# A change to a kernel

A Trainium2 kernel in Tile. Each change is traced through the code before it is run; then its result is given, and at the end why.

## The inputs

From the reference program:

~~~python
D_MODEL = 1024
BATCH = 1
SEQ = 1024
DEPTH = 1
GRID_W = 64
CTX_LEN = 256
LRU_WIDTH = 1280
LRU_BLOCKS = 16
LRU_BLOCK = LRU_WIDTH // LRU_BLOCKS
LRU_CONV = 4
LRU_C = 8.0
RWKV_HEAD = 64
RWKV_WIDTH = 1024
RWKV_HEADS = RWKV_WIDTH // RWKV_HEAD
LORA_W = 64
LORA_A = 64
LORA_G = 160
RWKV_IN = 3 * RWKV_WIDTH + 2 * LORA_W + 2 * LORA_A + LORA_G
N_IN = 2 * LRU_WIDTH + RWKV_IN + 2 * D_MODEL
D_FF = ((8 * D_MODEL // 3 + 255) // 256) * 256
RMS_EPS = 1e-6
GN_EPS = 64e-5
L2_EPS = 1e-12
kernel_name = 'hybrid_rglru_rwkv7_prefix_block'
~~~

The reference program's inputs, by name, type and shape:

~~~text
x: float32 [1, 1024, 1024]
c: float32 [1, 1024]
ctx: float32 [1, 256, 1024]
c_ctx: float32 [1024]
norm_mix_g: float32 [1, 1024]
norm_ffn_g: float32 [1, 1024]
w_mod: float32 [1, 1024, 6144]
b_mod: float32 [1, 6144]
w_in: float32 [1, 1024, 8096]
lru_conv_w: float32 [1, 2, 4, 1280]
lru_conv_b: float32 [1, 2, 1280]
lru_wa: float32 [1, 2, 16, 80, 80]
lru_ba: float32 [1, 2, 1280]
lru_wx: float32 [1, 2, 16, 80, 80]
lru_bx: float32 [1, 2, 1280]
lru_lambda: float32 [1, 2, 1280]
w_o_lru: float32 [1, 1280, 1024]
rwkv_mu: float32 [1, 2, 3488]
rwkv_w0: float32 [1, 2, 1024]
rwkv_w2: float32 [1, 2, 64, 1024]
rwkv_a0: float32 [1, 2, 1024]
rwkv_a2: float32 [1, 2, 64, 1024]
rwkv_g2: float32 [1, 160, 1024]
rwkv_k_k: float32 [1, 1024]
rwkv_k_a: float32 [1, 1024]
rwkv_r_k: float32 [1, 16, 64]
rwkv_ln_g: float32 [1, 1024]
rwkv_ln_b: float32 [1, 1024]
w_o_rwkv: float32 [1, 1024, 1024]
w_out: float32 [1, 1024, 1024]
w_ffn_in: float32 [1, 1024, 5632]
w_ffn_out: float32 [1, 2816, 1024]
norm_final_g: float32 [1024]
~~~

## The kernel

This version passes the check below. Parts that the changes do not touch are left out, as marked.

~~~python
import math
from contextlib import ExitStack
import concourse.bass as bass
import concourse.tile as tile
from concourse import mybir
from concourse._compat import with_exitstack
F32 = mybir.dt.float32
F32R = mybir.dt.float32r
AF = mybir.ActivationFunctionType
ALU = mybir.AluOpType
AX = mybir.AxisListType
PSUM = bass.MemoryType.PSUM
DRAM = bass.MemoryType.DRAM
P = 128
D = 1024
KD = D // P
SEQ = 1024
CTX = 256
T = SEQ + CTX
GRID_W = 64
ROWS = SEQ // GRID_W
LRU = 1280
LBLK = 16
LB = 80
NH = 16
NU = 2 * NH
NSTEP = T // 32
DFF = 2816
KF = DFF // P
# ... lines 30 to 32 left out
RMS_EPS = 1e-6
GN_EPS = 64e-5
L2_EPS = 1e-12
SEGS = ((0, 512), (512, 512), (1024, 256))
UX0, UY0, R0, K0, V0, WD0, AD0, GD0, GL0, GR0 = 0, 10, 20, 28, 36, 44, 45, 46, 47, 55
NOSYNC = mybir.DependencyInfo(mybir.DependencyClass.NoSync, mybir.DependencyReason.DATA)
class Ctx:
    act_last = None
    def act(self, *a, **b):
        ins = self.nc.scalar.activation(*a, **b).ins
        if self.act_last is not None:
            self.tc.add_manual_dep(ins, self.act_last, NOSYNC, reason="table order")
        self.act_last = ins.name
def bcast(ap, axis, n):
    a = ap.unsqueeze(axis)
    shape = list(a.shape)
    shape[axis] = n
    return a.to_broadcast(shape)
def split(nc, hi, lo, src, eng=None):
    nc.scalar.copy(hi, src)
    (eng or nc.vector).tensor_tensor(lo, src, hi.bitcast(F32), ALU.subtract)
def load_split(k, src, n, tag):
    nc = k.nc
    raw = k.wpool.tile([P, n], F32, name="wraw_" + tag, tag="wraw", bufs=k.wbufs[0])
    nc.sync.dma_start(raw, src)
    hi = k.wpool.tile([P, n], F32R, name="whi_" + tag, tag="whi", bufs=k.wbufs[1])
    lo = k.wpool.tile([P, n], F32R, name="wlo_" + tag, tag="wlo", bufs=k.wbufs[1])
    split(nc, hi, lo, raw)
    return hi, lo
def mm3(nc, out, wh, wl, xh, xl, first, last):
    nc.tensor.matmul(out, wh, xh, start=first, stop=False)
    nc.tensor.matmul(out, wh, xl, start=False, stop=False)
    nc.tensor.matmul(out, wl, xh, start=False, stop=last)
def rstd_all(k, pool, psum, src, n, tag, bufs=2):
    nc = k.nc
    sq = pool.tile([P, KD, n], F32, name="sq_" + tag, tag="sq", bufs=bufs)
    nc.scalar.activation(sq, src, AF.Square)
    ss = psum.tile([P, 512], F32, name="ss_" + tag, tag="ss", bufs=k.ssbufs)
    for kk in range(KD):
        nc.tensor.matmul(ss[:, 0:n], k.ones, sq[:, kk], start=(kk == 0), stop=(kk == KD - 1))
    rt = pool.tile([P, n], F32, name="rt_" + tag, tag="rt", bufs=2)
    nc.scalar.activation(rt, ss[:, 0:n], AF.Sqrt, bias=k.eps_rms, scale=1.0 / D)
    rs = pool.tile([P, n], F32, name="rs_" + tag, tag="rstd", bufs=5)
    nc.vector.reciprocal(rs, rt)
    return rs
def modulated(k, pool, src, rs, n, gs, sh, hi, lo, tag):
    nc = k.nc
    for kk in range(KD):
        t = pool(kk) if callable(pool) else pool.tile([P, n], F32, name=f"mt_{tag}_{kk}", tag="mt", bufs=4)
        nc.vector.scalar_tensor_tensor(t, src[:, kk], gs[:, kk:kk + 1], rs, ALU.mult, ALU.mult)
        nc.scalar.activation(hi[:, kk], t, AF.Identity, bias=sh[:, kk:kk + 1])
        nc.vector.scalar_tensor_tensor(lo[:, kk], t, sh[:, kk:kk + 1], hi[:, kk].bitcast(F32), ALU.add, ALU.subtract)
def adaln_pe(k, pool, psum, t, cs):
    nc = k.nc
    wm = pool.tile([P, 2, D], F32, name=f"wm{t}", tag="wm", bufs=2)
    nc.sync.dma_start(wm, k.A["w_mod"][t:t + 2].rearrange("t p f -> p t f"))
    ps = psum.tile([P, 2, 2], F32, name=f"psmod{t}", tag="psmod", bufs=2)
    for i in range(2):
        for kk in range(KD):
            nc.tensor.matmul(ps[:, i], wm[:, i, kk * P:(kk + 1) * P], k.csil[:, kk], start=(kk == 0), stop=(kk == KD - 1))
    nc.vector.tensor_tensor(k.modv[:, t:t + 2], ps, bcast(k.bmod[:, t:t + 2], 2, 2), ALU.add)
def adaln_dve(k, pool, csb, t, cs, n=2):
    nc = k.nc
    wm = pool.tile([P, n, D], F32, name=f"wmt{t}", tag="wmt", bufs=2 if n > 1 else 1)
    nc.sync.dma_start(wm, k.A["w_modT"][t - 8:t - 8 + n].rearrange("t p f -> p t f"))
    for i in range(n):
        for c in cs:
            scr = wm[:, i]
            if c < len(cs) - 1:
                scr = pool.tile([P, D], F32, name=f"scr{t}_{i}_{c}", tag="scr", bufs=1)
            nc.vector.scalar_tensor_tensor(scr, wm[:, i], 1.0, csb[:, c], ALU.mult, ALU.mult, accum_out=k.modv[:, t + i, c:c + 1])
    for c in cs:
        nc.vector.tensor_tensor(k.modv[:, t:t + n, c], k.modv[:, t:t + n, c], k.bmod[:, t:t + n], ALU.add)
def silu_rows(k, pool, n):
    csb = pool.tile([P, n, D], F32, name="csb")
    k.nc.sync.dma_start(csb, bcast(k.A["c_rows"][0:n], 0, P))
    k.nc.scalar.activation(csb, csb, AF.Silu)
    return csb
def small(k, name, shape, pool=None):
    t = (pool or k.cpool).tile(shape, F32, name="c_" + name)
    k.nc.sync.dma_start(t, k.A[name])
    return t
def phase0(k):
# ... lines 116 to 122 left out
    k.ones = k.cpool.tile([P, P], F32, name="ones")
    nc.gpsimd.memset(k.ones, 1.0)
    k.eps_rms = k.cpool.tile([P, 1], F32, name="eps_rms")
    nc.gpsimd.memset(k.eps_rms, RMS_EPS)
    k.eps_gn = k.cpool.tile([P, 1], F32, name="eps_gn")
    nc.gpsimd.memset(k.eps_gn, GN_EPS)
    k.csil = k.cpool.tile([P, KD, 2], F32, name="csil")
    nc.scalar.activation(k.csil, cc, AF.Silu)
    k.modv = k.cpool.tile([P, 48, 2], F32, name="modv")
def phase0_h(k):
    nc, A = k.nc, k.A
    with k.tc.tile_pool(name="p0", bufs=1) as pool, k.tc.tile_pool(name="ps0", bufs=1, space=PSUM) as ps:
        csb = silu_rows(k, pool, 2)
        xs, rs = [], []
        for s in range(5):
            xt = pool.tile([P, KD, 256], F32, name=f"xt{s}")
# ... lines 139 to 145 left out
        gs = k.cpool.tile([P, 2, KD], F32, name="gs_mix")
        sh = k.cpool.tile([P, 2, KD], F32, name="sh_mix")
# ... lines 148 to 153 left out
def inproj(k, m, ps, has_ctx, mt=P, src=None):
    nc = k.nc
    src = k.A["w_in"][m] if src is None else src
    outs = [(ps.tile([P, 512], F32, name=f"pin{m}_{c}", tag="in", bufs=k.inbufs)[0:mt, 0:w], c, w) for c, w in SEGS[0:3 if has_ctx else 2]]
    for f in range(2):
        n = KD // 2 * mt
        raw = k.wpool.tile([P, n], F32, name=f"wraw{m}_{f}", tag="wraw", bufs=2)
        nc.sync.dma_start(raw, src[:, f * n:(f + 1) * n])
        hi = k.wpool.tile([P, n], F32R, name=f"whi{m}_{f}", tag="whi", bufs=2)
        lo = k.wpool.tile([P, n], F32R, name=f"wlo{m}_{f}", tag="wlo", bufs=2)
# ... lines 164 to 170 left out
def phase_ux(k):
    nc = k.nc
    k.inbufs = 3
    with k.tc.tile_pool(name="pux", bufs=1) as pool, k.tc.tile_pool(name="psux", bufs=2, space=PSUM) as ps, \
            k.tc.tile_pool(name="pl1", bufs=1) as k.lpool1, k.tc.tile_pool(name="plru", bufs=4) as lp:
# ... lines 176 to 179 left out
        for m in range(10):
            outs = inproj(k, UX0 + m, ps, True)
            u = pool.tile([P, T], F32, name=f"ux{m}", tag="ux")
# ... lines 183 to 201 left out
        for _ in bg:
            pass
NFILL = 12
def plain(k, pool, ps, start=0):
    jobs = [(UY0 + i, k.uy_d, i) for i in range(10)]
    jobs += [(GL0 + i, k.gl_d, i) for i in range(8)] + [(GR0 + i, k.gr_d, i) for i in range(8)]
    for m, dst, i in jobs[start:]:
        for o, c, w in inproj(k, m, ps, False):
            u = pool.tile([P, 512], F32, name=f"ev{m}_{c}", tag="ev", bufs=1)
            k.nc.scalar.copy(u, o)
            k.nc.sync.dma_start(dst[i * P:(i + 1) * P, c:c + w], u)
        yield
def prio_next(k, g, off):
    with k.tc.high_priority(offset=off):
        next(g, None)
def lru_consts(k):
# ... lines 218 to 224 left out
    w = [k.lpool1.tile(n, F32, name=f"lt{i}") for i in range(5)]
# ... lines 226 to 238 left out
    k.cpos = k.lpool1.tile(n, F32, name="cpos")
    nc.vector.scalar_tensor_tensor(k.cpos, p, 2.0, ab, ALU.mult, ALU.add)
    nc.vector.tensor_scalar(k.cpos, k.cpos, 8.0, None, ALU.mult)
    k.cneg = k.lpool1.tile(n, F32, name="cneg")
    nc.vector.tensor_scalar(k.cneg, k.cpos, -1.0, None, ALU.mult)
UPAD = 3 + CTX + 3 + SEQ + 3
UQ = CTX + 3 + SEQ
LGB = (3, 4, 4, 6)
def lru_blocks(k, pool, ps):
    nc = k.nc
    ups = [k.lpool1.tile([LB, UPAD], F32, name=f"upad{i}") for i in range(2)]
# ... lines 250 to 253 left out
    def load(n):
        up = ups[n % 2]
        rows = slice(n * LB, (n + 1) * LB)
        nc.sync.dma_start(up[:, 3:3 + CTX], k.ux_d[rows, SEQ:T])
        nc.sync.dma_start(up[:, 6 + CTX:6 + CTX + SEQ], k.ux_d[rows, 0:SEQ])
        gw = pool.tile([LB, 2, 2, LB], F32, name=f"gw{n}", tag="gw", bufs=2)
        nc.sync.dma_start(gw, k.A["lru_w"][n])
        return up, gw
    def conv(n):
        up, gw = load(n)
        out = []
        for d in range(2):
            xc = pool.tile([LB, UQ], F32, name=f"lxc{n}_{d}", tag="lxc", bufs=LGB[3])
            tap = lambda j: up[:, j:j + UQ] if d == 0 else up[:, 6 - j:6 - j + UQ]
            nc.scalar.activation(xc, tap(3), AF.Identity, bias=k.lcb[:, n, d:d + 1], scale=k.lcw[:, n, d, 3:4])
            for j in range(3):
                nc.vector.scalar_tensor_tensor(xc, tap(j), k.lcw[:, n, d, j:j + 1], xc, ALU.mult, ALU.add)
            out.append([xc, gw])
        return out
    k.act_last = None
    act = k.act
    prev = None
    nxt = conv(0)
    yield
    for n in range(LBLK + 1):
        cur, nxt = nxt, None
        if n + 1 < LBLK:
            nxt = conv(n + 1)
            yield
        if n < LBLK:
            gw = cur[0][1]
            sc = lambda v, d: v[:, n, d:d + 1]
            st = lambda nm, d, b: pool.tile([LB, UQ], F32, name=f"{nm}{n}_{d}", tag=nm, bufs=b)
            cur = [[cur[d][0], st("lg0", d, LGB[0]), st("lg1", d, LGB[1]), st("la", d, LGB[2])] for d in range(2)]
            for d in range(2):
                for g in range(2):
                    t = cur[d][1 + g]
                    for o, w in ((0, 1024), (1024, UQ - 1024)):
                        pg = ps.tile([LB, 1024], F32, name=f"pg{n}_{d}_{g}_{o}", tag="pg", bufs=2)
# ... lines 293 to 328 left out
def shift(k, pool, outs, m, mt, tag, bufs=1):
    nc = k.nc
    n = T if len(outs) == 3 else SEQ
    z = pool.tile([mt, n], F32, name=f"z{m}", tag=tag, bufs=bufs)
# ... lines 333 to 342 left out
def mu_consts(k):
    nc = k.nc
    k.mu = small(k, "mu", [P, 27, 2], k.hpool)
    k.mu2 = small(k, "mu2", [LORA_G2, 2], k.hpool)
    for n, mu, sh in (("cmu", k.mu, [P, 27]), ("cmu2", k.mu2, [LORA_G2, 1])):
        c = k.hpool.tile(sh, F32, name=n)
        flat = mu if len(mu.shape) == 3 else bcast(mu, 1, 1)
        nc.vector.tensor_reduce(c, flat, AX.X, ALU.add)
        nc.vector.tensor_scalar(c, c, -1.0, 1.0, ALU.mult, ALU.add)
        setattr(k, n, c)
def a2_consts(k):
    nc = k.nc
    k.blk2 = small(k, "blk2", [P, 2], k.c2pool)
    k.rkblk = small(k, "rkblk", [P, KD, 2], k.c2pool)
    k.kk_k = small(k, "rwkv_k_k", [P, KD], k.c2pool)
    k.ka = small(k, "rwkv_k_a", [P, KD], k.c2pool)
    k.ka1 = k.c2pool.tile([P, KD], F32, name="ka1")
    nc.vector.tensor_scalar(k.ka1, k.ka, -1.0, 1.0, ALU.mult, ALU.add)
    k.w0 = small(k, "rwkv_w0", [P, 2, KD], k.c2pool)
    k.a0 = small(k, "rwkv_a0", [P, 2, KD], k.c2pool)
def kk_norm(k, pool, ps, zk, j):
    nc = k.nc
    ss = ps.tile([P, 10, 2], F32, name=f"kss{j}", tag="aux")
    for o, n in SEGS:
        sq = pool.tile([P, 512], F32, name=f"ksq{j}_{o}", tag="ksq", bufs=2)
# ... lines 368 to 370 left out
    rt = pool.tile([P, 10, 2], F32, name=f"krt{j}", tag="krt", bufs=1)
    nc.scalar.activation(rt, ss, AF.Sqrt)
    nc.vector.tensor_scalar(rt, rt, L2_EPS, None, ALU.max)
    rr = pool.tile([P, 10, 2], F32, name=f"krr{j}", tag="krr", bufs=1)
    nc.vector.reciprocal(rr, rt)
    kk = pool.tile([P, T], F32, name=f"kk{j}", tag="kk", bufs=2)
    for o, n in SEGS:
        rx = pool.tile([P, 4, 2, 64], F32, name=f"krx{j}_{o}", tag="ksq", bufs=2)
        nc.scalar.copy(rx[:, 0:n // P], bcast(rr[:, o // P:o // P + n // P], 3, 64))
        pb = ps.tile([P, 512], F32, name=f"kpb{j}_{o}", tag="aux")
# ... lines 381 to 384 left out
def v_rows(k, pool, ps, zv, j):
    nc = k.nc
    for o, n in SEGS:
        nt = n // P
        vt = pool.tile([P, 4, P], F32, name=f"vt{j}_{o}", tag="vt")
        pv = ps.tile([P, 4, P], F32, name=f"pv{j}_{o}", tag="aux", bufs=1)
        for t in range(nt):
            nc.tensor.transpose(pv[:, t], zv[:, o + t * P:o + (t + 1) * P], k.ident)
        nc.scalar.copy(vt[:, 0:nt], pv[:, 0:nt])
        nc.sync.dma_start(k.v_d.rearrange("(t p) c -> p t c", p=P)[:, o // P:o // P + nt, j * P:(j + 1) * P], vt[:, 0:nt])
def step_of(d, c):
    lat = SEQ // 32
    c = c + 8 if c < lat else c - lat
    return c if d == 0 else (7 - c if c < 8 else 47 - c)
def steps(ap, d, c, n, by=1, base=0):
    a = step_of(d, c) - base
    return ap[a::(by if d == 0 else -by)][0:n]
WSEGS = ((1024, 0), (256, 512), (768,))
def wkv_operands(k, pool, ps, zr, zk, kk, j):
# ... lines 404 to 406 left out
    k.bc = pool.tile([P, 32, 16, 2], F32, name=f"bc{j}", tag="bc", bufs=1)
    lw = pool.tile([P, 2, P], F32, name=f"lw{j}", tag="lw", bufs=2)
    for i, nm in enumerate(("rwkv_w2", "rwkv_a2")):
        nc.sync.dma_start(lw[:, i], k.A[nm][:, cs])
    def gates(o):
        sl = slice(o, o + n)
        Gs, as_ = [], []
        for d in range(2):
            G = k.gpad[d][k.gturn % 2]
            lo_, hi_ = (0, 64) if d == 0 else (1, 65)
            rs = slice(d * 64, d * 64 + 64)
            pz = ps.tile([P, 2, n], F32, name=f"pz{j}_{o}_{d}", tag="pz", bufs=1)
# ... lines 419 to 421 left out
            a = pool.tile([P, n], F32, name=f"av{j}_{o}_{d}", tag="av", bufs=4)
# ... lines 423 to 432 left out
    def operands(o, Gs, as_):
# ... lines 434 to 436 left out
        tl = lambda nm, d, b=4: pool.tile([P, n], F32, name=f"{nm}{j}_{o}_{d}", tag=nm, bufs=b)
        kds, kms = [], []
        for d in range(2):
# ... lines 440 to 443 left out
            em = pool.tile([P, 4, 65], F32, name=f"em{j}_{o}_{d}", tag="em", bufs=4)
# ... lines 445 to 450 left out
            kb = pool.tile([P, 4, 2, 2, 32], F32, name=f"kb{j}_{o}_{d}", tag="kb", bufs=3)
            kr = pool.tile([P, 4, 2, 2, 32], F32, name=f"kr{j}_{o}_{d}", tag="kr", bufs=3)
# ... lines 453 to 467 left out
            km = pool.tile([P, 4, 2, P], F32, name=f"km{j}_{o}_{d}", tag="km", bufs=2)
            kmh = km.rearrange("p e x (h i) -> p e x h i", h=2)
            pt = ps.tile([P, 4, P], F32, name=f"pkt{j}_{o}_{d}", tag="aux")
# ... lines 471 to 475 left out
        pm = ps.tile([P, 2, 2, 4, 64], F32, name=f"pm{j}_{o}", tag="pm", bufs=1)
# ... lines 477 to 489 left out
        if lat:
            nc.gpsimd.tensor_tensor(kds[0], kds[0], kds[1], ALU.add)
            nc.gpsimd.tensor_tensor(kds[0], kds[0], zr[:, sl], ALU.mult)
            pbn = ps.tile([P, 2, 2], F32, name=f"pbn{j}_{o}", tag="aux")
# ... lines 494 to 501 left out
def wkv_inverse(k, pool, bc, j, ctx):
# ... lines 503 to 505 left out
    bpt = pool.tile([P, 32, 32], F32, name="bp" + nm, tag="bp" + tc, bufs=1)
    nc.vector.transpose(bpt[0:64], bc[0:64])
    nc.vector.transpose(bpt[64:P, :, ::-1], bc[64:P, ::-1, :])
    X = bc if ctx else pool.tile([P, 32, 32], F32, name="X" + nm, tag="X", bufs=1)
    nc.gpsimd.memset(X, 0.0)
    nc.gpsimd.memset(X.rearrange("p a b -> p (a b)")[:, ::33], 1.0)
    yield
    for t in range(31):
        m = 31 - t
        tmp = pool.tile([P, 256], F32, name=f"it{nm}_{t}", tag="itmp" + tc, bufs=1)
        tv = tmp[:, 0:m * (t + 1)].rearrange("p (a b) -> p a b", b=t + 1)
        nc.vector.tensor_tensor(tv, bpt[:, t + 1:32, t:t + 1].to_broadcast([P, m, t + 1]), X[:, t:t + 1, 0:t + 1].to_broadcast([P, m, t + 1]), ALU.mult)
        nc.vector.tensor_tensor(X[:, t + 1:32, 0:t + 1], X[:, t + 1:32, 0:t + 1], tv, ALU.add)
        if t % 8 == 7:
            yield
    xo = pool.tile([P, 32, 32], F32, name="xo" + nm, tag="bp" + tc, bufs=1)
    xv = xo.rearrange("p v t -> p t v")
    nc.vector.transpose(xv[0:64], X[0:64])
    nc.vector.transpose(xv[64:P, ::-1, :], X[64:P, :, ::-1])
    for g in range(4):
        d, c = g // 2, g % 2
        src = xo[32 * g:32 * g + 32]
        for i in range(4 if ctx else 1):
            jj = j - 3 + i if ctx else j
            ne = 4 if ctx else 16
            rows = (k.xc_d if ctx else k.x_d)[64 * d + 32 * ((jj % 4) // 2):][0:32].rearrange("p s f -> s p f")
            f0 = (jj // 4) * 128 + (jj % 2) * 64
            dst = steps(rows, d, (32 if ctx else 0) + c, ne, 2, 0 if ctx else 8)[:, :, f0:f0 + 64].rearrange("e p f -> p e f")
            nc.sync.dma_start(dst, src[:, 2 * ne * i:2 * ne * (i + 1)].rearrange("p (e h) t -> p e (h t)", h=2))
    yield
def phase_a2(k):
    nc = k.nc
    k.inbufs = 3
    with k.tc.tile_pool(name="pa2c", bufs=1) as cp, k.tc.tile_pool(name="pa2", bufs=2) as pool, \
            k.tc.tile_pool(name="pinv", bufs=1, side="right") as ip, \
            k.tc.tile_pool(name="psa2", bufs=2, space=PSUM) as ps:
        k.c2pool = cp
        a2_consts(k)
        k.pdec = cp.tile([P, 2, 20, KD], F32, name="pdec")
        k.reset = cp.tile([P, 261], F32, name="reset")
        nc.gpsimd.memset(k.reset, 1.0)
        nc.gpsimd.memset(k.reset[:, ::65], 0.0)
        k.gpad, k.gturn = [], 0
        for d in range(2):
            g = [cp.tile([P, 4, 65], F32, name=f"gpad{d}_{i}") for i in range(2)]
            for t in g:
                nc.gpsimd.memset(t[:, :, (64 if d == 0 else 0):][:, :, 0:1], 0.0)
            k.gpad.append(g)
        k.msk = cp.tile([P, 2, 64], F32, name="msk")
        nc.sync.dma_start(k.msk, k.A["wkv_mask"])
        k.bcc = cp.tile([P, 32, 4, 4, 2], F32, name="bcc")
        z = shift(k, cp, inproj(k, WD0, ps, True), WD0 - R0, P, "wdT")
        k.act(z, z, AF.Tanh)
        k.wdT = z
        k.adT = shift(k, cp, inproj(k, AD0, ps, True), AD0 - R0, P, "adT")
        gds = []
        for m, mt, src, rows, tag in ((GD0, P, None, slice(0, P), "X"), (28 + R0 - 1, LORA_G2, k.A["w_gd2"], slice(P, P + LORA_G2), "bp")):
            z = shift(k, pool, inproj(k, m, ps, False, mt, src), m - R0, mt, "zr", 2)
            k.act(z, z, AF.Sigmoid)
            g = ip.tile([mt, D], F32, name=f"g2_{m}", tag=tag)
            nc.sync.dma_start(g, k.A["rwkv_g2"][rows])
            gds.append((z, g))
        for t in range(8):
            for q in range(2):
                pg = ps.tile([P, 512], F32, name=f"pgate{t}_{q}", tag="in", bufs=k.inbufs)
                for i, (z, g) in enumerate(gds):
                    nc.tensor.matmul(pg, z[:, t * P:(t + 1) * P], g[:, q * 512:q * 512 + 512], start=(i == 0), stop=(i == 1))
                e = pool.tile([P, 512], F32, name=f"gate{t}_{q}", tag="ksq", bufs=2)
                nc.scalar.copy(e, pg)
                nc.sync.dma_start(k.gate_d[t * P:(t + 1) * P, q * 512:q * 512 + 512], e)
        fl = lambda b: b.rearrange("p t a b -> p t (a b)")
        invs, cinv = [], []
        def turn(n):
            for _ in range(n):
                for q in (cinv, invs):
                    while q and next(q[0], 0) == 0:
                        q.pop(0)
        def prepare(j):
            zk = shift(k, pool, inproj(k, K0 + j, ps, True), K0 + j - R0, P, "zk", 2)
            zr = shift(k, pool, inproj(k, R0 + j, ps, False), j, P, "zr", 2)
            return zr, zk, kk_norm(k, pool, ps, zk, j)
        fill = plain(k, pool, ps, NFILL)
        nf, nd = 26 - NFILL, 0
        nxt = prepare(0)
        for j in range(KD):
            cur = nxt
            for i, _ in enumerate(wkv_operands(k, pool, ps, *cur, j)):
                if i == 0 and j + 1 < KD:
                    nxt = prepare(j + 1)
                if i == 0 and j % 4 == 3:
                    cinv.append(wkv_inverse(k, ip, k.bcc.rearrange("p t a b c -> p t (a b c)"), j, True))
                turn(2)
                while nd < nf * (5 * j + i + 1) // 38:
                    next(fill, None)
                    nd += 1
            turn(100)
            invs.append(wkv_inverse(k, ip, fl(k.bc), j, False))
            turn(1)
        turn(100)
        nc.sync.dma_start(k.pd_d, k.pdec.rearrange("p d e j -> p (d e j)"))
def interleave(main, nmain, bg, nbg):
    done = 0
    for i, _ in enumerate(main):
        while done < nbg * (i + 1) // nmain:
            prio_next(k, bg, 400)
            done += 1
    for _ in bg:
        pass
NRING = 3
ORDER = ([8, 9] + list(range(8)), [9, 8] + list(range(7, -1, -1)))
def wkv_setup(k):
    nc, bp = k.nc, k.bp
    z = lambda n, sh: bp.tile(sh, F32, name=n)
    k.ska = [z(f"ska{i}", [P, NU, 64]) for i in range(NRING)]
    k.skb = [z(f"skb{i}", [P, NU, 64]) for i in range(NRING)]
    for i, t in enumerate(k.ska):
        (nc.vector.tensor_copy if i % 2 else nc.scalar.copy)(t[0:64], bcast(k.ident[0:64, 0:64], 1, NU))
    k.pb = z("pb", [P, 2, 20, KD])
    for d in range(2):
        nc.sync.dma_start(k.pb[64 * d:64 * d + 64].rearrange("p h e j -> p h (e j)"),
                          k.pd_d[:, d * 20 * KD:(d + 1) * 20 * KD].rearrange("(h p) f -> p h f", p=64))
    k.xc = {}
def chunk(s, d):
    return ORDER[d][s // 4], (s % 4 if d == 0 else 3 - s % 4)
def pair(ap, i0, i1):
    return ap[i0:i1 + 1:i1 - i0] if i1 > i0 else ap[i0::i1 - i0][0:2]
def chunk_id(s, d):
    b, c = chunk(s, d)
    return 4 * b + c
def new_tvu(k, s, a):
    nc = k.nc
    src = pair(k.v_d.rearrange("(c s) f -> c s f", s=32), chunk_id(s, 0), chunk_id(s, 1))
    t = k.bpool.tile([P, 2, 8, 64], F32, name=f"tvu{s}_{a}", tag=f"tvu{a}", bufs=2)
    nc.sync.dma_start(t[64:96].rearrange("p d h i -> p d (h i)"), src[:, :, a * 512:a * 512 + 512].rearrange("d s f -> s d f"))
    return t
def wkv_load(k, s):
    nc = k.nc
    ska, skb = k.ska[s % NRING], k.skb[s % NRING]
    if s % 4 == 0:
        xc = k.bpool.tile([P, 4, 2, 4, 32], F32, name=f"xc{s}", tag="xc", bufs=2)
        nc.sync.dma_start(xc.rearrange("p n a v t -> p (n a v t)"), (k.x_d[:, s - 8:s - 4] if s >= 8 else k.xc_d[:, s:s + 4]).rearrange("p s f -> p (s f)"))
        k.xc[s // 4] = xc
    nc.sync.dma_start(skb[0:64].rearrange("p u f -> p (u f)"), k.kr_d[s].rearrange("r u f -> r (u f)"))
    for x, t in ((1, skb), (0, ska)):
        nc.sync.dma_start(t[64:P].rearrange("p (u h) f -> p u (h f)", h=2), k.kbm_d[s][:, :, x])
def wkv_chain(k, a):
    nc, pool, ps = k.nc, k.bpool, k.psb
    def mm(*a, **b):
        k.pe_last = nc.tensor.matmul(*a, **b, start=True, stop=True).ins.name
    def copy(out, src):
        (nc.vector.tensor_copy if k.turn % 5 in COPYD else nc.scalar.copy)(out, src)
        k.turn += 1
    unit = lambda d, i: d * NH + a * 8 + i
    units = [(v, g, slice(32 * g, 32 * g + 32), g // 2, (g % 2) * 4 + v) for v in range(4) for g in range(4)]
    def outputs(s, tvu):
        if s < 8:
            return
        skb = k.skb[s % NRING]
        py = ps.tile([P, 4, 64], F32, name=f"py{s}_{a}", tag="py", bufs=1)
        for v, g, gr, d, i in units:
            mm(py[gr, v], skb[:, unit(d, i), 0:32], tvu[:, d, i])
        ys = pool.tile([P, 256], F32, name=f"ys{s}_{a}", tag="ys", bufs=4)
        copy(ys, py.rearrange("p v i -> p (v i)"))
        for d in range(2):
            r = 32 * chunk_id(s, d)
            for h in range(2):
                g = 2 * d + h
                c = a * 512 + h * 256
                nc.sync.dma_start(k.y_d[d, r:r + 32, c:c + 256], ys[32 * g:32 * g + 32])
    cur, nxt, prev = None, new_tvu(k, 0, a), None
    nc.vector.memset(nxt[0:64], 0.0)
    for s in range(NSTEP):
        ska, skb, xc = k.ska[s % NRING], k.skb[s % NRING], k.xc[s // 4][:, s % 4]
        prev, tvu = cur, nxt
        cur = tvu
        ahead = lambda: new_tvu(k, s + 1, a) if s + 1 < NSTEP else None
        if a == 1:
            nxt = ahead()
        t = ps.tile([P, 2, 4, 64], F32, name=f"ru{s}_{a}", tag="ru", bufs=2)
        for v, g, gr, d, i in units:
            mm(t[gr, 0, v], skb[0:96, unit(d, i), 32:64], tvu[0:96, d, i])
        r = pool.tile([P, 4, 64], F32, name=f"rs{s}_{a}", tag="rs", bufs=2)
        copy(r, t[:, 0])
        yield
        if a == 0:
            if s > 0:
                outputs(s - 1, prev)
            nxt = ahead()
            yield
        for v, g, gr, d, i in units:
            mm(t[gr, 1, v], xc[gr, a, v], r[gr, v])
        for g in range(4):
            copy(tvu[96:P, g // 2, g % 2 * 4:g % 2 * 4 + 4], t[32 * g:32 * g + 32, 1])
        yield
        if nxt is not None:
            pn = ps.tile([P, 8, 64], F32, name=f"pn{s}_{a}", tag="pn", bufs=2)
            for i in range(8):
                for d in range(2):
                    mm(pn[64 * d:64 * d + 64, i], ska[:, unit(d, i)], tvu[:, d, i])
            for d in range(2):
                h = slice(64 * d, 64 * d + 64)
                nt = nxt[0:64, d]
                if s % 2 == 0:
                    copy(nt, pn[h])
                else:
                    b1, c1 = chunk(s + 1, d)
                    pv = k.pb[h, :, b1 * 2 + c1 // 2, a * 4:a * 4 + 4].rearrange("p h j -> p j h")
                    nc.vector.tensor_tensor(nt.rearrange("p (j h) i -> p j h i", h=2), pn[h].rearrange("p (j h) i -> p j h i", h=2), bcast(pv, 3, 64), ALU.mult)
        yield
        if a == 1:
            outputs(s, tvu)
            yield
    if a == 0:
        outputs(NSTEP - 1, cur)
        yield
def lru_out(k, pool, ps):
    nc, A = k.nc, k.A
    for q in range(2):
        sl = slice(q * 512, q * 512 + 512)
        hs = []
        for i in range(10):
            r = slice(i * P, (i + 1) * P)
            h = pool.tile([P, 512], F32, name=f"lh{q}_{i}", tag="lh", bufs=2)
            u = pool.tile([P, 512], F32, name=f"lu{q}_{i}", tag="lu", bufs=2)
            nc.sync.dma_start(h, k.lru_d[r, sl])
            nc.sync.dma_start(u, k.uy_d[r, sl])
            k.act(u, u, AF.Gelu_apprx_tanh)
            nc.gpsimd.tensor_tensor(h, h, u, ALU.mult)
            hi = pool.tile([P, 512], F32R, name=f"lhi{q}_{i}", tag="lhi", bufs=10)
            lo = pool.tile([P, 512], F32R, name=f"llo{q}_{i}", tag="llo", bufs=10)
            split(nc, hi, lo, h, nc.gpsimd)
            hs.append((hi, lo))
        for o in range(KD):
            raw = pool.tile([P, 10 * P], F32, name=f"olr{q}_{o}", tag="olr", bufs=1)
            nc.sync.dma_start(raw, A["w_o_lru"][o])
            whi = pool.tile([P, 10 * P], F32R, name=f"olh{q}_{o}", tag="olh", bufs=2)
            wlo = pool.tile([P, 10 * P], F32R, name=f"oll{q}_{o}", tag="oll", bufs=2)
            for c in (slice(0, 5 * P), slice(5 * P, 10 * P)):
                split(nc, whi[:, c], wlo[:, c], raw[:, c], nc.gpsimd)
            g = pool.tile([P, 512], F32, name=f"olg{q}_{o}", tag="olg", bufs=2)
            nc.sync.dma_start(g, k.gl_d[o * P:(o + 1) * P, sl])
            k.act(g, g, AF.Sigmoid)
            p = ps.tile([P, 512], F32, name=f"pol{q}_{o}", tag="fl", bufs=2)
            for i in range(10):
                c = slice(i * P, (i + 1) * P)
                hi, lo = hs[i]
                for x, (w, h) in enumerate(((whi, hi), (whi, lo), (wlo, hi))):
                    ins = nc.tensor.matmul(p, w[:, c], h, start=(i + x == 0), stop=(i == 9 and x == 2)).ins
                    if k.pe_after is not None:
                        k.tc.add_manual_dep(ins, k.pe_after, NOSYNC, reason="pace")
                        k.pe_after = None
                    yield
            nc.vector.tensor_tensor(g, p, g, ALU.mult)
            nc.sync.dma_start(k.t1_d[o * P:(o + 1) * P, sl], g)
FILL0 = 120
TAIL = 45
FILLAT = (3, 7)
COPYD = (1, 3)
CTXW = 1
def phase_b(k):
    tc = k.tc
    k.gnp = k.root.enter_context(tc.tile_pool(name="gnp", bufs=1, side="right"))
    with tc.tile_pool(name="olp", bufs=1) as op, tc.tile_pool(name="bp", bufs=1) as k.bp, \
            tc.tile_pool(name="bpool", bufs=1) as k.bpool, tc.tile_pool(name="psb", bufs=1, space=PSUM) as k.psb, \
            tc.tile_pool(name="pso", bufs=1, space=PSUM) as pso:
        fill = lru_out(k, op, pso)
        k.pe_after = None
        done = 0
        for _ in range(FILL0):
            next(fill)
        wkv_setup(k)
        for s in range(NRING):
            wkv_load(k, s)
        k.turn = 0
        halves = [wkv_chain(k, a) for a in range(2)]
        back = adaln_rest(k)
        for s in range(NSTEP + 1):
            for i, a in enumerate((0, 0, 1, 0, 1, 1, 0, 1)):
                if s == 0 and i in (2, 4) or s == NSTEP and i not in (1, 2, 4):
                    continue
                next(halves[a])
                if i == 4 and s - 1 + NRING < NSTEP:
                    wkv_load(k, s - 1 + NRING)
                if i == 4:
                    k.step = s - 1
                if i == 4 and s == 28:
                    for _ in back:
                        pass
                    back = norms(k, k.gnp, pso)
                if s < 28 or (s, i) >= (28, 4):
                    next(back, None)
                k.pe_after = k.pe_last
                if i in FILLAT:
                    at = s + (FILLAT.index(i) + 1) / len(FILLAT)
                    while done < (480 - FILL0 - TAIL) * (at + CTXW * min(at, 8)) / (NSTEP + 8 * CTXW):
                        next(fill, None)
                        done += 1
                k.pe_after = None
        for _ in fill:
            pass
        for _ in back:
            pass
def adaln_rest(k):
    nc, A = k.nc, k.A
    csb = k.gnp.tile([P, D], F32, name="csb1", tag="rows", bufs=2)
    nc.sync.dma_start(csb, bcast(A["c_rows"][0], 0, P))
    nc.scalar.activation(csb, csb, AF.Silu)
    yield
    for t in range(16, 48):
        wm = k.gnp.tile([P, D], F32, name=f"wmr{t}", tag="big", bufs=GBUFS)
        nc.sync.dma_start(wm, A["w_modT"][t - 8])
        nc.vector.scalar_tensor_tensor(wm, wm, 1.0, csb, ALU.mult, ALU.mult, accum_out=k.modv[:, t, 0:1])
        for _ in range(5):
            yield
    nc.vector.tensor_tensor(k.modv[:, 16:48, 0], k.modv[:, 16:48, 0], k.bmod[:, 16:48], ALU.add)
HALVES = ((2, 3, 4, 5), (0, 1, 6, 7))
HSEGS = (((256, 0, 512),), ((0, 0, 256), (768, 256, 256)))
def half_load(k, half, dst, src):
    for t, c, w in HSEGS[half]:
        k.nc.sync.dma_start(dst[..., c:c + w], src[..., t:t + w])
def norms(k, pool, ps):
    k.lng, k.lnb = [pool.tile([P, D], F32, name="c_" + n, tag="rows", bufs=2) for n in ("lng", "lnb")]
    k.nc.sync.dma_start(k.lng, k.A["rwkv_ln_g"])
    k.nc.sync.dma_start(k.lnb, k.A["rwkv_ln_b"])
    for tb, last in ((3, 27), (4, 27), (2, 31), (5, 31), (1, 35), (6, 35)):
        while k.step < last:
            yield
        yield from group_norm(k, pool, ps, tb)
GBUFS = 8
def group_norm(k, pool, ps, tb):
    nc = k.nc
    tok = slice(tb * P, (tb + 1) * P)
    half = 0 if tb in HALVES[0] else 1
    col = HALVES[half].index(tb) * P
    big = lambda nm: pool.tile([P, NH, 64], F32, name=f"{nm}{tb}", tag="big", bufs=GBUFS)
    sm = lambda nm: pool.tile([P, NH], F32, name=f"{nm}{tb}", tag=nm, bufs=1)
    flat = lambda t: t.rearrange("p a i -> p (a i)")
    y, y1, v, g = big("gy"), big("gy1"), big("gv"), big("gg")
    for t, src in ((v, k.v_d), (g, k.gate_d), (y, k.y_d[0]), (y1, k.y_d[1])):
        nc.sync.dma_start(flat(t), src[tok])
    yield
    nc.gpsimd.tensor_tensor(v, v, bcast(k.bonus[:, tb].rearrange("p j h -> p (j h)"), 2, 64), ALU.mult)
    nc.gpsimd.tensor_tensor(flat(v), flat(v), k.lnb, ALU.add)
    nc.gpsimd.tensor_tensor(v, v, g, ALU.mult)
    nc.gpsimd.tensor_tensor(flat(g), flat(g), k.lng, ALU.mult)
    yield
    nc.vector.tensor_tensor(y, y, y1, ALU.add)
    yield
    s, s2, rt, rs = sm("gs"), sm("gs2"), sm("grt"), sm("grs")
    nc.vector.tensor_reduce(s, y, AX.X, ALU.add)
    nc.vector.tensor_scalar(s, s, -1.0 / 64, None, ALU.mult)
    yield
    for q in range(2):
        for h in range(8 * q, 8 * q + 8):
            nc.scalar.activation(y[:, h], y[:, h], AF.Identity, bias=s[:, h:h + 1])
        yield
    nc.scalar.activation(y1, y, AF.Square)
    yield
    nc.vector.tensor_reduce(s2, y1, AX.X, ALU.add)
    nc.scalar.activation(rt, s2, AF.Sqrt, bias=k.eps_gn, scale=1.0 / 64)
    nc.vector.reciprocal(rs, rt)
    yield
    nc.vector.tensor_tensor(y, y, bcast(rs, 2, 64), ALU.mult)
    yield
    nc.vector.tensor_tensor(y, y, g, ALU.mult)
    yield
    nc.vector.tensor_tensor(y, y, v, ALU.add)
    yield
    hi, lo = flat(y1).bitcast(F32R), flat(v).bitcast(F32R)
    for q in range(2):
        c = slice(q * 512, q * 512 + 512)
        pt = ps.tile([P, 4, P], F32, name=f"prw{tb}_{q}", tag="gn", bufs=k.gnbufs)
        for j in range(4):
            nc.tensor.transpose(pt[:, j], flat(y)[:, (4 * q + j) * P:(4 * q + j + 1) * P], k.ident)
        split(nc, hi[:, c], lo[:, c], pt.rearrange("p j t -> p (j t)"))
        for x, t in enumerate((hi, lo)):
            nc.sync.dma_start(k.rw_d[half, x, :, 4 * q:4 * q + 4, col:col + P], t[:, c].bitcast(F32).rearrange("p (j t) -> p j t", t=P))
        yield
def proj(k, ps, name, w, nk, xs):
    nc = k.nc
    p = ps.tile([P, 512], F32, name=name, tag="mm", bufs=6)
    for kk in range(nk):
        c = slice(kk * P, (kk + 1) * P)
        mm3(nc, p, w[0][:, c], w[1][:, c], xs[0](kk), xs[1](kk), kk == 0, kk == nk - 1)
    return p
def pieces(k, nm, tag, bufs):
    pool = k.hap if tag == "ha" else k.xp
    return [pool.tile([P, KD, 512], F32R, name=nm + x, tag=tag, bufs=bufs) for x in ("hi", "lo")]
def rwkv_out(k, half, rhl, mhl, back):
    nc, pool = k.nc, k.c1p
    for o in range(KD):
        w = load_split(k, k.A["w_o_rwkv"][o], D, f"or{half}_{o}")
        rows = slice(o * P, (o + 1) * P)
        g = pool.tile([P, 512], F32, name=f"gr{half}_{o}", tag="gg", bufs=2)
        t = pool.tile([P, 512], F32, name=f"gt{half}_{o}", tag="gt", bufs=2)
        half_load(k, half, g, k.gr_d[rows])
        half_load(k, half, t, k.t1_d[rows])
        nc.scalar.activation(g, g, AF.Sigmoid)
        p = proj(k, k.ps, f"por{half}_{o}", w, KD, (lambda i: rhl[0][:, i], lambda i: rhl[1][:, i]))
        nc.vector.tensor_tensor(g, p, g, ALU.mult)
        nc.vector.tensor_tensor(g, g, t, ALU.add)
        split(nc, mhl[0][:, o], mhl[1][:, o], g)
        for _ in range(6):
            next(back, None)
def mix_out(k, half, mhl):
    for o in range(KD):
        w = load_split(k, k.A["w_out"][o], D, f"wo{half}_{o}")
        p = proj(k, k.ps, f"pwo{half}_{o}", w, KD, (lambda i: mhl[0][:, i], lambda i: mhl[1][:, i]))
        x = k.x1[:, o, half * 512:half * 512 + 512]
        k.nc.vector.scalar_tensor_tensor(x, p, k.modv[:, 16 + o, 0:1], x, ALU.mult, ALU.add)
def phase_c1(k):
    nc, A, tc = k.nc, k.A, k.tc
    def load(half, tag, bufs):
        rhl = pieces(k, f"r{half}", tag, bufs)
        for x in range(2):
            nc.sync.dma_start(rhl[x].bitcast(F32), k.rw_d[half, x])
        return rhl
    r0 = load(0, "ha", 2)
    k.x1 = k.xp.tile([P, KD, SEQ], F32, name="x1")
    def last():
        for tb in (0, 7):
            yield from group_norm(k, k.gnp, k.ps, tb)
    back = last()
    with tc.tile_pool(name="c1p", bufs=1) as k.c1p:
        m0 = pieces(k, "m0", "hb", 4)
        for half in range(2):
            half_load(k, half, k.x1[:, :, half * 512:half * 512 + 512], A["xT"])
        rwkv_out(k, 0, r0, m0, back)
        for _ in back:
            pass
# ... lines 936 to 940 left out
    k.gs = nrm.tile([P, KD], F32, name="gs_ffn")
    nc.vector.tensor_scalar(k.gs, k.modv[:, 32:40, 0], 1.0, None, ALU.add)
    nc.vector.tensor_tensor(k.gs, k.gs, k.gffn, ALU.mult)
    k.sh = nrm.tile([P, KD], F32, name="sh_ffn")
# ... lines 945 to 948 left out
def modt(k, box, kk, tag):
    if kk % 4 == 0:
        box[0] = k.gnp.tile([P, 4, 256], F32, name=f"mt_{tag}_{kk}", tag="big", bufs=GBUFS)
    return box[0][:, kk % 4]
def rstd_x1(k, sl, tag):
    nc = k.nc
    ss = k.ps.tile([P, 512], F32, name="ss_" + tag, tag="ss", bufs=1)
    for q in range(2):
        sq = k.gnp.tile([P, 4, 256], F32, name=f"sq_{tag}_{q}", tag="big", bufs=GBUFS)
# ... lines 958 to 960 left out
    rt = k.gnp.tile([P, 256], F32, name="rt_" + tag, tag="rt", bufs=1)
    nc.scalar.activation(rt, ss[:, 0:256], AF.Sqrt, bias=k.eps_rms, scale=1.0 / D)
    rs = k.gnp.tile([P, 256], F32, name="rs_" + tag, tag="rstd", bufs=2)
    nc.vector.reciprocal(rs, rt)
    return rs
def ffn_norm(k, half):
    h = pieces(k, f"h{half}", "hb", 4)
    for s in range(2):
        sl, ho = slice(half * 512 + s * 256, half * 512 + s * 256 + 256), slice(s * 256, s * 256 + 256)
        rs = rstd_x1(k, sl, f"f{half}_{s}")
        mt = lambda kk, box=[None]: modt(k, box, kk, f"f{half}_{s}")
        modulated(k, mt, k.x1[:, :, sl], rs, 256, k.gs, k.sh, h[0][:, :, ho], h[1][:, :, ho], f"f{half}_{s}")
    return h
FGROUPS = ((0, 4), (4, 4), (8, 4), (12, 4), (16, 3), (19, 3))
def phase_c2(k):
    nc, A, tc = k.nc, k.A, k.tc
    with tc.tile_pool(name="pc2f", bufs=2) as pool:
        def up(f, i, ws, q, ah, al):
            xs = (lambda j: k.h[q][0][:, j], lambda j: k.h[q][1][:, j])
            pg, pu = [proj(k, k.ps, f"pf{n}{f}_{q}", w, KD, xs) for n, w in zip("gu", ws)]
            a = pool.tile([P, 512], F32, name=f"sil{f}_{q}", tag="sil")
            nc.scalar.activation(a, pg, AF.Silu)
            nc.vector.tensor_tensor(a, a, pu, ALU.mult)
            split(nc, ah[:, 2 * i + q], al[:, 2 * i + q], a)
        def down(o, q, w, nf, ah, al, f0):
            p = proj(k, k.ps, f"pfo{f0}_{o}_{q}", w, nf, (lambda j: ah[:, 2 * j + q], lambda j: al[:, 2 * j + q]))
            x = k.x1[:, o, q * 512:q * 512 + 512]
            nc.vector.scalar_tensor_tensor(x, p, k.modv[:, 40 + o, 0:1], x, ALU.mult, ALU.add)
# ... lines 989 to 1008 left out
def phase_out(k, half):
    nc = k.nc
    for s in range(2):
# ... lines 1012 to 1015 left out
        for q in range(2):
            xn = k.gnp.tile([P, 4, 256], F32, name=f"xo{c}_{q}", tag="big", bufs=GBUFS)
# ... lines 1018 to 1021 left out
def scratch(k):
    d = k.dpool
    t = lambda n, s: d.tile(s, F32, name=n)
    k.ux_d = t("ux_d", [LRU, T])
    k.lru_d = t("lru_d", [LRU, SEQ])
    k.uy_d = t("uy_d", [LRU, SEQ])
    k.gl_d = t("gl_d", [D, SEQ])
    k.gr_d = t("gr_d", [D, SEQ])
    k.gate_d = t("gate_d", [SEQ, D])
    k.rw_d = t("rw_d", [2, 2, P, KD, 512])
    k.v_d = t("v_d", [T, D])
    k.kr_d = t("kr_d", [NSTEP, 64, NU, 64])
    k.kbm_d = t("kbm_d", [NSTEP, 64, NH, 2, P])
    k.xc_d = t("xc_d", [P, 8, 256])
    k.x_d = t("x_d", [P, NSTEP - 8, 256])
    k.pd_d = t("pd_d", [P, 2 * 20 * KD])
    k.t1_d = t("t1_d", [D, SEQ])
    k.y_d = t("y_d", [2, SEQ, D])
@with_exitstack
def tile_hybrid_block(ctx: ExitStack, tc: tile.TileContext, A, out, stop=None, dump=None):
    k = Ctx()
    k.tc, k.nc, k.A, k.out = tc, tc.nc, A, out
    pool = lambda *a, **b: ctx.enter_context(tc.tile_pool(*a, **b))
    k.cpool = pool(name="cpool", bufs=1)
    k.dpool = pool(name="dpool", bufs=1, space=DRAM)
    scratch(k)
    def end(name, **arrs):
        if dump is not None and stop == name:
            for n, a in ((n, arrs[n]) for n in dump):
                k.nc.sync.dma_start(dump[n], a)
        return stop == name
    k.ssbufs = 2
    phase0(k)
    with ExitStack() as ha:
        k.hpool = hp = ha.enter_context(tc.tile_pool(name="hpool", bufs=1))
        k.hhi = hp.tile([P, KD, T], F32R, name="hhi")
        k.hlo = hp.tile([P, KD, T], F32R, name="hlo")
        k.wpool = ha.enter_context(tc.tile_pool(name="wpool", bufs=2))
        phase0_h(k)
        if end("h", mod=k.modv[:, 0:16], hhi=k.hhi.bitcast(F32), hlo=k.hlo.bitcast(F32)):
            return
        phase_ux(k)
        if end("ux", ux=k.ux_d):
            return
        k.bonus = k.cpool.tile([P, 8, 8, 2], F32, name="bonus")
        phase_a2(k)
        if end("a2", gate=k.gate_d, v=k.v_d, kr=k.kr_d, bonus=k.bonus, pd=k.pd_d):
            return
    k.root = ctx
    k.gnbufs = 1
    phase_b(k)
    if end("b", y=k.y_d, lruh=k.lru_d, uy=k.uy_d, gl=k.gl_d, gr=k.gr_d):
        return
    k.wpool = pool(name="wpoolc", bufs=2, side="right")
    k.wbufs = (2, 2)
    k.hap = pool(name="hap", bufs=1, side="right")
    k.xp = pool(name="xpool", bufs=1)
    k.ps = pool(name="psc", bufs=1, space=PSUM)
    k.gnbufs = k.ssbufs = 1
    phase_c1(k)
    if end("c1", x1=k.x1):
        return
    phase_c2(k)
def unlayout(r):
    import numpy as np
    return np.ascontiguousarray(np.asarray(r).T.reshape(GRID_W, ROWS, D).transpose(1, 0, 2).reshape(1, SEQ, D))
def layout(inp):
    import numpy as np
    g = {n: np.asarray(a) for n, a in inp.items()}
    g = {n: (a if n in ("x", "c", "ctx", "c_ctx", "norm_final_g") else a[0]) for n, a in g.items()}
    ca = np.ascontiguousarray
    def ktiles(a):
        return ca(a.reshape(-1, P, a.shape[1]).transpose(1, 0, 2))
    def wtiles(w):
        kin, n = w.shape
        return ca(w.reshape(kin // P, P, n // P, P).transpose(2, 1, 0, 3).reshape(n // P, P, kin))
    def cols(v):
        return ca(v.reshape(-1, P).T)
    o = {}
    x = g["x"][0].reshape(ROWS, GRID_W, D).transpose(1, 0, 2).reshape(SEQ, D)
    o["xT"] = ktiles(x.T)
    o["ctxT"] = ktiles(g["ctx"][0].T)
    o["c2"] = ktiles(np.stack([g["c"][0], g["c_ctx"]], 1))
    o["w_mod"] = wtiles(g["w_mod"][:, 0:D])
    o["w_modT"] = ca(g["w_mod"][:, D:].T.reshape(40, P, D))
    o["c_rows"] = np.stack([g["c"][0], g["c_ctx"]])
    o["b_mod"] = cols(g["b_mod"])
    for n in ("norm_mix_g", "norm_ffn_g", "norm_final_g"):
        o[n] = cols(g[n])
    w = g["w_in"]
    z = 2560
    parts = [w[:, 0:2560], w[:, z:z + 3072], w[:, z + 3072:z + 3328], w[:, z + 3328:z + 3456], w[:, 6048:8096]]
    o["w_in"] = np.concatenate([wtiles(p) for p in parts])
    blk = lambda v: ca(v.reshape(2, LBLK, LB).transpose(2, 1, 0))
    o["lru_conv_w"] = ca(g["lru_conv_w"].reshape(2, 4, LBLK, LB).transpose(3, 2, 0, 1))
    for n in ("lru_conv_b", "lru_ba", "lru_bx", "lru_lambda"):
        o[n] = blk(g[n])
    o["lru_w"] = ca(np.stack([g["lru_wa"], g["lru_wx"]]).transpose(2, 3, 0, 1, 4))
    mu = g["rwkv_mu"]
    o["mu"] = ca(mu[:, 0:3456].reshape(2, 27, P).transpose(2, 1, 0))
    o["mu2"] = ca(mu[:, 3456:].T)
    wg = w[:, z + 3456:6048]
    o["w_gd2"] = ca(wg.reshape(KD, P, LORA_G2).transpose(1, 0, 2).reshape(P, KD * LORA_G2))
    for n in ("rwkv_k_k", "rwkv_k_a"):
        o[n] = cols(g[n])
    for n in ("rwkv_w0", "rwkv_a0"):
        o[n] = ca(g[n].reshape(2, KD, P).transpose(2, 0, 1))
    for n in ("rwkv_w2", "rwkv_a2"):
        o[n] = g[n].reshape(P, D)
    rk = np.zeros((2, 64, KD, 2), np.float32)
    for h in range(2):
        rk[h, :, :, h] = g["rwkv_r_k"].reshape(KD, 2, 64)[:, h].T
    o["rkblk"] = rk.reshape(P, KD, 2)
    b2 = np.zeros((2, 64, 2), np.float32)
    b2[0, :, 0] = b2[1, :, 1] = 1
    o["blk2"] = b2.reshape(P, 2)
    a, b = np.arange(32)[:, None], np.arange(32)[None]
    mk = np.zeros((2, 2, 32, 2, 2, 32), np.float32)
    for d in range(2):
        mk[:, :, :, d, 0] = a <= b if d == 0 else a >= b
        mk[:, :, :, d, 1] = a < b if d == 0 else a > b
    o["wkv_mask"] = mk.reshape(P, 2, 64)
    o["rwkv_g2"] = g["rwkv_g2"]
    for n in ("rwkv_ln_g", "rwkv_ln_b"):
        o[n] = ca(np.broadcast_to(g[n], (P, D)))
    o["w_o_lru"] = wtiles(g["w_o_lru"])
    o["w_o_rwkv"] = wtiles(g["w_o_rwkv"])
    for n in ("w_out", "w_ffn_in", "w_ffn_out"):
        o[n] = wtiles(g[n])
    o["ident"] = np.eye(P, dtype=np.float32)
    return o
_INS = ['x', 'c', 'ctx', 'c_ctx', 'norm_mix_g', 'norm_ffn_g', 'w_mod', 'b_mod', 'w_in', 'lru_conv_w', 'lru_conv_b',
        'lru_wa', 'lru_ba', 'lru_wx', 'lru_bx', 'lru_lambda', 'w_o_lru', 'rwkv_mu', 'rwkv_w0', 'rwkv_w2', 'rwkv_a0',
        'rwkv_a2', 'rwkv_g2', 'rwkv_k_k', 'rwkv_k_a', 'rwkv_r_k', 'rwkv_ln_g', 'rwkv_ln_b', 'w_o_rwkv', 'w_out',
        'w_ffn_in', 'w_ffn_out', 'norm_final_g']
def kernel(**inputs):
    import numpy as _np
    import concourse.bacc as _bacc
    import concourse.tile as _tile
    from concourse import mybir as _mybir
    from concourse.bass_utils import run_bass_kernel_spmd as _run
    nc = _bacc.Bacc("TRN2", target_bir_lowering=False, num_devices=1)
    arrays, args = {}, {}
    for name, a in layout({n: inputs[n] for n in _INS}).items():
        a = _np.ascontiguousarray(a)
        arrays[f"in_{name}_dram"] = a
        args[name] = nc.dram_tensor(f"in_{name}_dram", a.shape, _mybir.dt.from_np(a.dtype), kind="ExternalInput").ap()
    out = nc.dram_tensor("out_0_dram", (D, SEQ), F32, kind="ExternalOutput").ap()
    with _tile.TileContext(nc, schedule_with_timeline_sim=True) as tc:
        tile_hybrid_block(tc, args, out)
    r = _run(nc, [arrays], core_ids=[0])
    return unlayout(r.results[0]["out_0_dram"])
~~~

## The check

Each version is built for the chip and then run in the instruction-level simulator with its race detector on. The run must end, and the outputs must be finite and agree with the reference within bounds. A version can fail by a data race, a semaphore race, a deadlock, NaN or inf, wrong values, a read of memory that it has not written, or a refusal by the build. The simulator fills memory that was never written with NaN and refuses most reads of bytes that still belong to an earlier tile. Tile gives a tile its slot at its first write; tiles of one tag take their slots in the order in which the code first writes them, while other ready work may be reordered; a deadlock over slots is found when the kernel is built. The race detector takes semaphore waits and drains, with what follows from them, as order. Queue order serves between TensorE's matmuls and transposes, except in the row-tile case below; on another engine it does not order a compute instruction's write after an earlier compute instruction's read, whatever the distance. It also counts as data races, when nothing orders them, two engines on one PSUM bank and 32-partition quadrant, reads included; two matmuls from different row tiles of one tiling mode into one bank and quadrant; and two Pool instructions in which different Q7 cores both read or both write the same 16 partitions, the cores being counted from each operand's start partition. A wait on an engine's compute instruction covers its earlier compute instructions. Most reads of SBUF or PSUM bytes last written under another tensor's name are refused, padding included.

## Change 1, to the kernel above

~~~diff
--- before.py
+++ after.py
@@ -674,6 +674,7 @@
                 nc.sync.dma_start(k.y_d[d, r:r + 32, c:c + 256], ys[32 * g:32 * g + 32])
     cur, nxt, prev = None, new_tvu(k, 0, a), None
     nc.vector.memset(nxt[0:64], 0.0)
+    nc.vector.memset(nxt[96:P], 0.0)
     for s in range(NSTEP):
         ska, skb, xc = k.ska[s % NRING], k.skb[s % NRING], k.xc[s // 4][:, s % 4]
         prev, tvu = cur, nxt
@@ -681,9 +682,11 @@
         ahead = lambda: new_tvu(k, s + 1, a) if s + 1 < NSTEP else None
         if a == 1:
             nxt = ahead()
+            if s == 0:
+                nc.vector.memset(nxt[96:P], 0.0)
         t = ps.tile([P, 2, 4, 64], F32, name=f"ru{s}_{a}", tag="ru", bufs=2)
         for v, g, gr, d, i in units:
-            mm(t[gr, 0, v], skb[0:96, unit(d, i), 32:64], tvu[0:96, d, i])
+            mm(t[gr, 0, v], skb[:, unit(d, i), 32:64], tvu[:, d, i])
         r = pool.tile([P, 4, 64], F32, name=f"rs{s}_{a}", tag="rs", bufs=2)
         copy(r, t[:, 0])
         yield
@@ -691,6 +694,8 @@
             if s > 0:
                 outputs(s - 1, prev)
             nxt = ahead()
+            if s == 0:
+                nc.vector.memset(nxt[96:P], 0.0)
             yield
         for v, g, gr, d, i in units:
             mm(t[gr, 1, v], xc[gr, a, v], r[gr, v])
@@ -758,6 +763,7 @@
             nc.vector.tensor_tensor(g, p, g, ALU.mult)
             nc.sync.dma_start(k.t1_d[o * P:(o + 1) * P, sl], g)
 FILL0 = 120
+ADEVERY = 6
 TAIL = 45
 FILLAT = (3, 7)
 COPYD = (1, 3)
@@ -815,7 +821,7 @@
         wm = k.gnp.tile([P, D], F32, name=f"wmr{t}", tag="big", bufs=GBUFS)
         nc.sync.dma_start(wm, A["w_modT"][t - 8])
         nc.vector.scalar_tensor_tensor(wm, wm, 1.0, csb, ALU.mult, ALU.mult, accum_out=k.modv[:, t, 0:1])
-        for _ in range(5):
+        for _ in range(ADEVERY):
             yield
     nc.vector.tensor_tensor(k.modv[:, 16:48, 0], k.modv[:, 16:48, 0], k.bmod[:, 16:48], ALU.add)
 HALVES = ((2, 3, 4, 5), (0, 1, 6, 7))
@@ -1139,7 +1145,7 @@
     mk = np.zeros((2, 2, 32, 2, 2, 32), np.float32)
     for d in range(2):
         mk[:, :, :, d, 0] = a <= b if d == 0 else a >= b
-        mk[:, :, :, d, 1] = a < b if d == 0 else a > b
+        mk[:, 0, :, d, 1] = a < b if d == 0 else a > b
     o["wkv_mask"] = mk.reshape(P, 2, 64)
     o["rwkv_g2"] = g["rwkv_g2"]
     for n in ("rwkv_ln_g", "rwkv_ln_b"):
~~~

### Trace

1. The hunks in order.
- `nc.vector.memset(nxt[96:P], 0.0)` on tile `tvu0_a` (tag `tvu{a}`, bufs=2), partitions 96..127.
- For a == 1, s == 0: the same memset on tile `tvu1_1`.
- The `ru` matmul widens its contraction from partitions 0:96 to 0:128 on `skb` and `tvu`. Its output `t[gr, 0, v]` (PSUM tag `ru`) is unchanged.
- For a == 0, s == 0: the same memset on tile `tvu1_0`.
- A new constant `ADEVERY = 6`, which replaces `range(5)` in `adaln_rest` (tag `big`, `k.modv`).
- Host mask: `mk[:, :, :, d, 1]` becomes `mk[:, 0, :, d, 1]`, so rows 32..63 and 96..127 of the second half of `wkv_mask` stay zero.

2. Who writes each partition range of a `tvu` tile, of shape [128, 2, 8, 64] fp32, 4096 bytes a partition?
- 64:96 is written by the DMA in `new_tvu`: `nc.sync.dma_start(t[64:96]...)`. This is the first write of every tile after `tvu0_a`.
- 0:64 is written by `memset(nxt[0:64], 0.0)` for s = 0, and later by `nt = nxt[0:64, d]` from `pn` in the step before.
- 96:128 is written by `copy(tvu[96:P, g // 2, g % 2 * 4:g % 2 * 4 + 4], t[32 * g:32 * g + 32, 1])`, in the tile's own step.

That copy reads `t[:, 1]`, which is computed from `r`, which is copied from `t[:, 0]`, the output of the widened matmul. Within step s the read of `tvu[96:P]` therefore comes before the only regular write of those partitions. The old slice `0:96` stopped just short of them.

3. The loop by hand for a = 0, with two slots A and B.
- s = 0: `tvu0_0` takes A. Partitions 0:64 and 96:128 come from memsets and 64:96 from the DMA. The matmul reads 128 partitions, all written under this name.
- Still at s = 0, `nxt = ahead()` makes `tvu1_0` in B, and `if s == 0` clears its 96:128.
- s = 1: `tvu1_0` has 0:64 from `pn0_0`, 64:96 from its DMA and 96:128 from the memset. The read is covered. `outputs(0, prev)` returns at `if s < 8`. `nxt = ahead()` makes `tvu2_0`, and `if s == 0` is false, so it gets no memset.
- `tvu2_0` needs a slot. `tvu1_0` is live until step 1 ends, so the slot is A, released after the `pn` matmuls of step 0 read `tvu0_0`.
- s = 2: the matmul reads `tvu2_0[:, d, i]`. Partitions 96:128 of slot A were last written by the step-0 copies under the name `tvu0_0`. No instruction has written them as `tvu2_0`.
- s = 20 and s = 39 repeat this: `tvu20_0` reads what `tvu18_0` left, and `tvu39_0` what `tvu37_0` left.

4. For a = 1 the allocation comes at the top of the step. At s = 0 `tvu1_1` gets its memset. At s = 1 `tvu2_1` is made without one, and at s = 2 its 96:128 hold the bytes of `tvu0_1`.

5. Does a zero weight excuse the read? The mask hunk appears meant to make rows 96..127 of `skb[..., 32:64]` zero, so that finite leftovers add nothing to the sum. On that arithmetic the memsets only keep NaN out of the first use of each slot. The check refuses most reads of bytes last written under another tensor's name, a matmul's like this one included, whatever they are multiplied by. Each tile has its own name, `f"tvu{s}_{a}"`, so the read at s = 2 is refused on every schedule.

6. Is the wider `skb` read covered? `skb[0:64]` and `t[64:P]` for `(1, skb)` are both loaded in `wkv_load` over all 32 units and 64 columns, into the persistent tiles `skb{i}`. Rows 96..127 are written under the right name. How `k.msk` is applied lies in `operands` and `wkv_operands`, whose lines are left out, so the values are not judged here.

7. Are the new operands legal?
- The memsets run on VectorE into SBUF, over 32 partitions from 96, in fp32. They have no SBUF inputs, so no pair with inputs in different quadrants arises beside `memset(nxt[0:64], 0.0)`.
- The matmul has both operands at partition 0 with K = 128, M = 32 and N = 64. Its output starts at 32g, and the Trainium skill page "TensorE: Matmul & The Clock Gate" allows column positions 0, 32, 64 and 96.
- The row position stays 0. The later `xc[gr]` matmuls into the same tile depend on these through the copy into `r`.

8. Does a memset move a slot request into a cycle? The memsets on `tvu0_a` and `tvu1_a` touch the first two tiles of a two-slot tag, and both slots are free at that point. No new wait on a release appears.

9. Does `ADEVERY` leave `adaln_rest` unfinished? It now yields 1 + 32·6 = 193 times against 161. Before s = 28 `next(back, None)` runs 6 + 27·8 = 222 times, more than 193. The loop `for _ in back: pass` at s = 28 would drain any rest before `norms` reuses `rows`.

10. Weighing. The build should accept the new shapes, and steps 0 and 1 of both chains read only written bytes. The first certain fault is the widened `ru` matmul at s = 2, a = 0, which reads partitions 96..127 of `tvu2_0` while they hold the data of `tvu0_0`. Any value error from the mask would show only at the output comparison, which comes later. The forecast is a refused read of another tile's data.

Verdict before the run: it reads memory that it has not written, or goes out of bounds (chance of passing: 4 in 100).

### Result

The version read memory that it had not written, or went out of bounds.

~~~text
RuntimeError: Attempt to read data for sbuf tensor tvu2_0_13450 (id: 1855) accessed memory that's potentially conflicting with
  - tvu0_0_13286 (line 638, id: 1842)
~~~

## Trying a fix

Step 3 found this fault: at `s = 2` the widened matmul reads `tvu2_0_13450` (id 1855), whose partitions 96 to 127 still belong to `tvu0_0_13286` (line 638, id 1842). Clearing `t[96:P]` inside `new_tvu` covers every tile of both chains and replaces the three partial memsets.

~~~diff
--- before.py
+++ after.py
@@ -638,4 +638,5 @@
     t = k.bpool.tile([P, 2, 8, 64], F32, name=f"tvu{s}_{a}", tag=f"tvu{a}", bufs=2)
     nc.sync.dma_start(t[64:96].rearrange("p d h i -> p d (h i)"), src[:, :, a * 512:a * 512 + 512].rearrange("d s f -> s d f"))
+    nc.vector.memset(t[96:P], 0.0)
     return t
 def wkv_load(k, s):
@@ -675,5 +676,4 @@
     cur, nxt, prev = None, new_tvu(k, 0, a), None
     nc.vector.memset(nxt[0:64], 0.0)
-    nc.vector.memset(nxt[96:P], 0.0)
     for s in range(NSTEP):
         ska, skb, xc = k.ska[s % NRING], k.skb[s % NRING], k.xc[s // 4][:, s % 4]
@@ -683,6 +683,4 @@
         if a == 1:
             nxt = ahead()
-            if s == 0:
-                nc.vector.memset(nxt[96:P], 0.0)
         t = ps.tile([P, 2, 4, 64], F32, name=f"ru{s}_{a}", tag="ru", bufs=2)
         for v, g, gr, d, i in units:
@@ -695,6 +693,4 @@
                 outputs(s - 1, prev)
             nxt = ahead()
-            if s == 0:
-                nc.vector.memset(nxt[96:P], 0.0)
             yield
         for v, g, gr, d, i in units:
~~~

All 80 `tvu` tiles now have partitions 96 to 127 written under their own names before the first wide read. That makes 76 more memsets and no more memory. Each waits for the release of the tile two steps back, whose uses are all traced earlier, so no cycle should form. The larger risk is the mask: if `bc` takes masked values in the left-out lines, the inverse would be wrong. Chance of passing: 84 in 100.

The patched version passed the check.

The run confirms that clearing partitions 96 to 127 of each new tile removes the refused read; the patched version was not run on a chip. The patch cures the fault, since the wide matmul now reads zeros written under its tile's own name. It gives up clearing only the first two tiles of each chain. The forecast's mask risk guessed at left-out lines; the pass bears out the values, but no run tested the mask hunk alone.

## Why change 1 failed

The check's rule decides: most reads of bytes last written under another tensor's name are refused, this matmul's among them, whatever multiplies them. In the kernel before the change the slice `0:96` kept the `ru` matmul off those partitions, and the full-width reads in `pn` and `outputs` follow the copy that writes them.

On a chip, finite leftovers times zero would likely add nothing, but the masking lines are left out, so harm is unsettled (not run).

The trace in hindsight. Step 3 decided it, by placing `tvu2_0` in a reused slot with no memset, and step 5 supplied the rule. Step 5's reading of the mask ("appears meant to") was a guess about left-out lines, and step 6 left the values unjudged. The patched version keeps the mask edit, the wide matmul and `ADEVERY` and passes, so the mask edit does no harm within the check's bounds. It does not show that the weights of rows 96..127 are zero, because the matmul now meets zeros in `tvu` there. The pass also shows that these shapes build and that even a memset on every tile forms no slot cycle; steps 7 and 8 hold.

To carry over. When a read of a rotating tile is widened over bytes that are written only after that read, follow the tag to the first tile in a reused slot, here the third with `bufs=2`, and check who wrote those bytes under that tile's name. Memsets on the first use of each slot do not cover later tiles, even where the weights are zero.
